# A change to a kernel

A Trainium2 kernel in raw Bass. Each change is traced through the code before it is run; then its result is given, and at the end why.

## The inputs

From the reference program:

~~~python
D_MODEL = 1024
BATCH = 1
SEQ = 256
DEPTH = 1
DEC_BATCH = 8
DEC_SEQ = 1
PAST_LEN = 2048
PAGE_SIZE = 128
HG_HEADS = 8
HG_KEY = 128
HG_VAL = D_MODEL // HG_HEADS
HG_KW = HG_HEADS * HG_KEY
HG_VW = HG_HEADS * HG_VAL
HG_CHUNK = 32
POOL_WINDOWS = (2, 4, 8, 16)
POOL_GROUPS = 4
POOL_W = D_MODEL
POOL_GW = POOL_W // POOL_GROUPS
POOL_BUF = 15
N_EXPERTS = 32
TOP_K = 4
D_FF = D_MODEL
SWIGLU_LIMIT = 7.0
SWIGLU_ALPHA = 1.702
MOE_BLOCK = 128
PLE_DIM = 256
EPS = 1e-6
IN_COLS = 2 * HG_KW + 2 * HG_VW + POOL_W + 2 * D_MODEL
kernel_name = "hgrn2_pool_gated_moe_ple_step"
_drawn_inputs = setup_inputs
def setup_inputs(seed: int = 0) -> dict:
    key = jax.random.key(seed)
    ks = iter(jax.random.split(key, 32))
    def nrm(shape, scale):
        return scale * jax.random.normal(next(ks), shape, jnp.float32)
    def gain(shape):
        return 1.0 + nrm(shape, 0.05)
    return {
        "x_prompt": nrm((BATCH, SEQ, D_MODEL), 1.0),
        "x_sample": nrm((DEC_BATCH, DEC_SEQ, D_MODEL), 1.0),
        "p_prompt": nrm((DEPTH, BATCH, SEQ, PLE_DIM), 1.0),
        "p_sample": nrm((DEPTH, DEC_BATCH, DEC_SEQ, PLE_DIM), 1.0),
        "state_hgrn": nrm((DEPTH, DEC_BATCH, HG_HEADS, HG_KEY, HG_VAL), 0.5),
        "state_pool": nrm((DEPTH, DEC_BATCH, POOL_BUF, POOL_W), 1.0),
        "g_mix": gain((DEPTH, D_MODEL)),
        "w_in": nrm((DEPTH, D_MODEL, IN_COLS), D_MODEL ** -0.5),
        "hg_lb_logits": nrm((DEPTH + 1, HG_KW), 0.1),
        "hg_norm": gain((DEPTH, HG_VAL)),
        "w_pool": nrm((DEPTH, POOL_GROUPS, POOL_GW, POOL_GW), POOL_GW ** -0.5),
        "pool_scale": gain((DEPTH, POOL_W)),
        "w_out": nrm((DEPTH, D_MODEL, D_MODEL), D_MODEL ** -0.5),
        "g_ffn": gain((DEPTH, D_MODEL)),
        "w_router": nrm((DEPTH, D_MODEL, N_EXPERTS), D_MODEL ** -0.5),
        "b_router": nrm((DEPTH, N_EXPERTS), 0.01),
        "w_gate": nrm((DEPTH, N_EXPERTS, D_MODEL, D_FF), D_MODEL ** -0.5),
        "b_gate": nrm((DEPTH, N_EXPERTS, D_FF), 0.01),
        "w_up": nrm((DEPTH, N_EXPERTS, D_MODEL, D_FF), D_MODEL ** -0.5),
        "b_up": nrm((DEPTH, N_EXPERTS, D_FF), 0.01),
        "w_down": nrm((DEPTH, N_EXPERTS, D_FF, D_MODEL), D_FF ** -0.5),
        "b_down": nrm((DEPTH, N_EXPERTS, D_MODEL), 0.01),
        "g_ple": gain((DEPTH, D_MODEL)),
        "w_ple_gate": nrm((DEPTH, D_MODEL, D_MODEL), D_MODEL ** -0.5),
        "w_ple_proj": nrm((DEPTH, PLE_DIM, D_MODEL), PLE_DIM ** -0.5),
        "g_final": gain((D_MODEL,)),
    }
def setup_inputs(seed=0):
    import zlib
    import numpy as np
    out = dict(_drawn_inputs(seed))
    spreads = {}
    factors = {'b_gate': 8.0, 'b_up': 8.0, 'b_down': 8.0, 'g_ple': 7.31}
    for name, (base, spread) in spreads.items():
        noise = np.random.default_rng([zlib.crc32(name.encode()), seed]).standard_normal(out[name].shape)
        drawn = base * np.exp(spread * noise) if base else spread * noise
        out[name] = __import__('jax').numpy.asarray(drawn.astype(out[name].dtype))
    for name, factor in factors.items():
        out[name] = (out[name] * factor).astype(out[name].dtype)
    return out
~~~

## The kernel

This version passes the check below. Parts that the changes do not touch are left out, as marked.

~~~python
from contextlib import ExitStack
import numpy as np
import concourse.bass as bass
from concourse import mybir
F32 = mybir.dt.float32
I32 = mybir.dt.int32
U32 = mybir.dt.uint32
ALU = mybir.AluOpType
ACT = mybir.ActivationFunctionType
AX_X = mybir.AxisListType.X
P = 128
D = 1024
SEQ = 256
NS = 8
T = SEQ + NS
# ... lines 16 to 21 stand in the diff
NCH = SEQ // CH
WINDOWS = (2, 4, 8, 16)
BUF = 15
NE = 32
TOPK = 4
CAP = 64
# ... lines 28 to 31 left out
EPS = 1e-6
FAR = 4096.0
HALF = 512
PLE = 256
GRAN = 2048
# ... lines 37 to 45 left out
NSLOT = 4
def bank_jobs():
    jobs = []
# ... lines 49 to 60 stand in the diff
    jobs.append((("os",), 7, "v"))
    jobs += [(("gT", c), c % 4, "v") for c in range(KD)]
    jobs += [(("gaT", c), c % 4, "a") for c in range(4)]
    for n in range(4):
        jobs.append((("score", n // 2, n % 2), 5 + n % 3, "v"))
# ... lines 66 to 93 left out
def build(nc, x_prompt, x_sample, p_prompt, p_sample, state_hgrn, state_pool, g_mix, w_in,
# ... lines 95 to 97 left out
    jobs = bank_jobs()
    order = {name: n for n, (name, _, _) in enumerate(jobs)}
    drainer = {name: e for name, _, e in jobs}
    drain_count, before = {}, {}
    seen, last = {"a": 0, "v": 0}, {}
    for name, bank, e in jobs:
        seen[e] += 1
        drain_count[name] = seen[e]
        before[name] = last.get(bank)
        last[bank] = name
    with ExitStack() as ctx:
        def sem(name):
            return ctx.enter_context(nc.semaphore(name))
        arena = ctx.enter_context(nc.sbuf_tensor("arena", [P, 53208], F32))
        bank = [ctx.enter_context(nc.psum_tensor(f"bank{n}", [P, HALF], F32)) for n in range(8)]
# ... lines 113 to 117 left out
        def view(start, floats, rows=P):
            return arena[0:rows, start:start + floats]
        R = take(NGRAN * GRAN)
        X = take(3 * D)
        HT = take(KD * T)
        HG = take(5 * KD * T)
        V = take(3 * D)
        OG = take(3 * D)
        BAND = take(4 * (144 + P))
        TMP = take(2 * HALF)
        G0 = take(D)
        G12 = take(2 * D)
        ident = view(take(P), P)
# ... lines 131 to 136 left out
        selw = view(take(32), 32).rearrange("p (g b) -> p g b", g=4)
        wr = view(take(KD * NE), KD * NE).rearrange("p (k e) -> p k e", k=KD)
        LB = take(8)
# ... lines 140 to 146 stand in the diff
        br_b = view(take(NE), NE)
        gple = view(take(KD), KD)
        gmix = view(take(KD), KD)
        gffn_4 = view(take(KD), KD)
        power = view(take(1), 1)
        stat = view(take(32), 32)
# ... lines 153 to 165 left out
        hT = heads(HT)
# ... lines 167 to 191 left out
        wpool = view(HG, 2048).rearrange("p (g k n) -> p g k n", g=4, k=2)
        wout = view(R + 8 * GRAN, 8192).rearrange("p (k n) -> p k n", k=KD)
        gran = [view(HG + (g - 8) * GRAN if 8 <= g < 12 else R + (g if g < 8 else g - 4) * GRAN, GRAN).rearrange(
            "p (j n) -> p j n", j=2) for g in range(RING)]
# ... lines 196 to 202 stand in the diff
        xT_e = view(G12, D)
        y_sb = sig_sb = act_sb = view(G12 + D, D)
        g_sb = actT = view(TMP, D)
        u_sb = view(G0, D)
# ... lines 207 to 238 left out
        s_pool = sem("pool_step")
# ... lines 240 to 242 left out
        s_x = [sem(f"x_tile{t}_loaded") for t in range(NT)]
# ... lines 244 to 246 left out
        ld = {n: sem(f"{n}_loaded") for n in names}
        s_rows = sem("normalised_rows_ready")
        s_sumsq = sem("squares_summed")
        s_sqs = sem("squares_of_sample_rows_summed")
        s_osq = sem("sample_output_rms_ready")
        s_lb = sem("lower_bound_ready")
# ... lines 253 to 273 left out
        s_used = sem("granule_used")
# ... lines 275 to 281 left out
        s_xTg = sem("turned_x_without_last_pair_times_gain")
        s_ust = sem("pooling_rows_stored")
# ... lines 284 to 289 stand in the diff
        s_actr = sem("activation_ready")
        s_xg = sem("gathered_rows_in_psum")
# ... lines 292 to 299 left out
        s_mixed = sem("combined_slice_added_to_turned_x")
# ... lines 301 to 308 left out
        s_dloop = sem("vector_step_in_expert")
        s_sq3 = sem("squares_before_gate_summed")
        s_r3 = sem("rms_before_gate_ready")
# ... lines 312 to 317 stand in the diff
        s_kept = sem("old_pool_rows_stored")
        s_out = sem("outputs_stored")
        n_out = [0]
        def fill_done(ins, name):
            ins.then_inc(filled, 1)
        def wait_filled(eng, name):
            eng.wait_ge(filled, order[name] + 1)
        def wait_drained(eng, name):
            eng.wait_ge(drained[drainer[name]], drain_count[name])
        def drain_done(ins, name):
            ins.then_inc(drained[drainer[name]], 1)
# ... lines 329 to 342 left out
        def halves(h):
            return slice(h * HALF, (h + 1) * HALF)
# ... lines 345 to 348 left out
        def piece(name):
            _, t, n = name
# ... lines 351 to 359 left out
        def turned_bank(name, dst, copy):
            _, t, half = name
            n = TS[t]
            ks_ = slice(4 * half, 4 * half + 4) if t < 2 else slice(0, KD)
            src = job_bank(name)[:, 0:(ks_.stop - ks_.start) * n].rearrange("p (k t) -> p k t", t=n)
# ... lines 365 to 373 left out
        def _(sp):
# ... lines 375 to 377 left out
            for c, (_, col) in enumerate(W_CHUNKS):
# ... lines 379 to 383 left out
                if c > 0:
                    sp.dma_start(w_slot[c % NSLOT], wi[:, :, col:col + HALF]).then_inc(s_w[c % NSLOT], 16)
            parts_4 = [w.rearrange("o e (g p j) n -> (o e) g p j n", j=4, p=P) for w in (w_gate, w_up, w_down)]
            ple_4 = w_ple_gate[0].rearrange("(g p j) n -> g p j n", j=4, p=P)
            def source(at_, e):
                n, m, g, one = at_ // 24, at_ // 8 % 3, at_ // 2 % 4, at_ % 2
                return parts_4[m][e + 2 * n + one, g // 2, :, 2 * (g % 2):2 * (g % 2) + 2]
            def load_first(at_, used):
                sp.wait_ge(s_used, used)
                if at_ in early:
                    sp.dma_start(early[at_], source(at_, 0)).then_inc(s_early[at_], 16)
                else:
                    sp.dma_start(gran[place_of(at_)], source(at_, 0)).then_inc(s_gr[place_of(at_)], 16)
            def load_twins(i, e, count):
                for at_ in range(count):
                    sp.wait_ge(s_used, 2 * NGRAN * i + 2 * at_ + 4)
                    sp.dma_start(twin[at_ % (RING // 2)], parts_4[at_ // 4 % 3][e + 2 * (at_ // 12) + at_ % 2, at_ // 2 % 2])\
                      .then_inc(s_twin[at_ % (RING // 2)], 16)
            def load_experts(i, e, ats=range(2 * NGRAN * PER)):
                for at_ in ats:
                    sp.wait_ge(s_used, 2 * NGRAN * i + at_ + 3)
                    sp.dma_start(gran[at_ % RING], source(at_, e)).then_inc(s_gr[at_ % RING], 16)
            def load_ple(blocks):
                used = NGRAN * NE * blocks + 3
                for g in range(4):
                    sp.wait_ge(s_used, used + g)
                    sp.dma_start(gran[g], ple_4[g // 2, :, 2 * (g % 2):2 * (g % 2) + 2]).then_inc(s_ple[g], 16)
                sp.wait_ge(s_used, used + 5)
                sp.dma_start(gfin_b, g_final.partition_broadcast(P)).then_inc(ld["gfin"], 16)
            def store_y(r):
                for n, (dst, src) in enumerate(((y_prompt[0, toks(0), :], yout[:, 0, :]),
# ... lines 415 to 417 left out
                    if n == 2:
                        sp.wait_ge(s_yout_a, r + 1)
                    else:
                        sp.wait_ge(s_yout, 3 * r + (1, 2, 0, 3)[n])
                    sp.dma_start(dst, src).then_inc(s_out, 16)
                sp.wait_ge(s_out, 16 * (4 * r + 4))
            wait_filled(sp, ("o", 1, 1))
            sp.dma_start(wpool, w_pool[0].rearrange("g (k p) n -> p g k n", p=P)).then_inc(ld["wpool"], 16)
            sp.wait_ge(s_stst, 16)
            for k in range(4):
                sp.dma_start(wout[:, 2 * k:2 * k + 2], w_out[0].rearrange("(k p) n -> p k n", p=P)[
                    :, 2 * k:2 * k + 2]).then_inc(ld["wout"], 16)
# ... lines 430 to 450 stand in the diff
            load_twins(PAIRS - PER, NE - 2 * PER, NGRAN)
            load_experts(PAIRS - PER, NE - 2 * PER, range(2 * NGRAN, 2 * NGRAN * PER - 2))
            for j in range(2):
                for one in range(2):
                    at_ = 2 * NGRAN * PER - 2 + one
                    sp.wait_ge(s_used, 2 * NGRAN * (PAIRS - PER) + at_ + 3)
                    done = s_gr[at_ % RING] if j else s_half[one]
                    sp.dma_start(gran[at_ % RING][:, j, :], source(at_, NE - 2 * PER)[:, j, :]).then_inc(done, 16)
# ... lines 459 to 468 left out
        def _(pool):
            chain = [0]
            def step(ins):
                chain[0] += 1
                ins.then_inc(s_pool, 1)
                pool.wait_ge(s_pool, chain[0])
# ... lines 475 to 479 left out
            pool.memset(stat, 0.0).then_inc(s_const, 1)
# ... lines 481 to 496 left out
            for g, w in enumerate(WINDOWS):
# ... lines 498 to 502 left out
                step(pool.affine_select(out=m, in_=m, compare_op=ALU.is_ge, fill=0.0, base=-(BUF + 1 - w),
                                        pattern=[[-BUF, 8]], channel_multiplier=1))
                step(pool.affine_select(out=m, in_=m, compare_op=ALU.is_ge, fill=0.0, base=BUF - 1,
                                        pattern=[[BUF, 8]], channel_multiplier=-1))
            pool.memset(dm8[:, 0, 0:1], 1.0).then_inc(s_const, 1)
            wait_filled(pool, ("hT", 2, 0))
            for t in range(NT):
                for c in range(2):
                    ins = pool.tensor_copy(by_fours(v[lanes(t), t, :])[:, c], every_fourth(x[lanes(t), t, :])[:, c])
                step(ins)
            for t in range(NT):
# ... lines 514 to 516 left out
            for b in range(NS):
                pool.dma_start(s0[:, b], state_hgrn[0, b].rearrange("h k v -> k h v")).then_inc(ld["s0"], 16)
# ... lines 519 to 534 left out
            pool.dma_start(bufrows[0:NS * BUF], rows_of).then_inc(ld["bufrows"], 16)
# ... lines 536 to 540 left out
            for r in range(4):
                rows = slice(r * NE, (r + 1) * NE)
                pool.dma_start(bias_gu[rows], (b_gate, b_up)[r // 2][0][:, halves(r % 2)]).then_inc(ld["bias"], 16)
                pool.dma_start(bias_dd[rows], b_down[0][:, halves(r % 2)]).then_inc(ld["bdown"], 16)
# ... lines 545 to 547 left out
            for r in range(4):
                rows = slice(r * NE, (r + 1) * NE)
                step(pool.tensor_copy(esel[rows].rearrange("p (e c) -> p e c", e=2),
                                      ident[rows, r * NE:r * NE + 2].unsqueeze(2).to_broadcast([NE, 2, CAP])))
            for r in range(4):
                rows = slice(r * NE, (r + 1) * NE)
# ... lines 554 to 560 stand in the diff
                for n, t in enumerate((0, 2, 1)):
                    pool.wait_ge(s_sq3, 3 * r1 + n + 1)
# ... lines 563 to 569 stand in the diff
                    for c in range(1, parts_):
                        more_ = stat[lanes(t), first + c:first + c + 1]
                        pool.wait_ge(s_sqf, 6 * r1 + n + c)
# ... lines 573 to 578 stand in the diff
                finish(1)
        @block.tensor
        def _(pe):
            def begin(name):
                if before[name]:
                    wait_drained(pe, before[name])
            def turn_half_rows(tag, src, t, half, n_used=0):
# ... lines 586 to 588 left out
                for j, k in enumerate(ks_):
                    ins = pe.transpose(job_bank(name)[:, j * n:(j + 1) * n], src[0:n, t, k * P:(k + 1) * P],
                                       ident[0:n, 0:n])
                    if n_used and k != ks_[-1]:
                        n_used -= 1
                        ins.then_inc(s_used, 1)
                fill_done(ins, name)
                return n_used
            def turn_rows(tag, src, ready, n_used=0, tiles=range(NT)):
                for t in tiles:
                    pe.wait_ge(*ready(t))
                    for half in range(2 if t < 2 else 1):
                        n_used = turn_half_rows(tag, src, t, half, n_used)
            def keep_warm(n, out, width=256):
                for _ in range(n):
                    pe.matmul(out[:, 0:width], ident, x[:, 0, 0:width], start=True, stop=True)
            def wait_turned(tag, tiles=range(NT)):
# ... lines 606 to 638 left out
            def sample_rows(kind, chunks):
# ... lines 640 to 645 left out
                for k in range(KD):
                    for j in range(4):
                        c, at_ = chunks[j // per], width * (j % per)
                        ins = pe.matmul(job_bank(name)[32 * j:32 * j + NS, 0:width], hT[:, k, toks(2)],
                                        w_slot[c % NSLOT][:, k, at_:at_ + width], start=(k == 0), stop=(k == KD - 1))
                        if k == KD - 1:
                            fill_done(ins, (kind, "s", j))
# ... lines 653 to 666 stand in the diff
                begin(("q", h))
            for k in range(KD):
                pe.wait_ge(s_w0[k // 2], 16)
# ... lines 670 to 674 left out
            for kind in ("q", "f"):
                for h in range(4 if kind == "q" else 0, H):
                    c = chunk_no[(kind, h // 4)]
                    wait_chunk(c)
                    begin((kind, h))
                    for k in range(KD):
                        ins = pe.matmul(job_bank((kind, h))[:, 0:T],
# ... lines 682 to 692 stand in the diff
            begin(("os",))
            pe.wait_ge(s_qm, 1)
            pe.wait_ge(ld["s0"], 16 * NS)
# ... lines 696 to 923 left out
            def hp(one):
                return slice(CAP * one, CAP * one + CAP)
# ... lines 926 to 954 left out
            def pair(i0, n, opening=False, late=False, biased=False, last=False, project_tiles=False, alone=False, twins=False,
                     next_twins=False):
                i = i0 + n
                n_used = 2 if twins else 1
                def granules(m, g, n=n, twins=twins):
                    for one in range(2):
                        at_ = 2 * NGRAN * n + 8 * m + 2 * g + one
                        if twins:
                            at_ = NGRAN * n + 4 * m + g // 2 * 2 + one
                            pe.wait_ge(s_twin[at_ % (RING // 2)], i0 * (16 * 2 * NGRAN // RING) - 48 + 16 * (at_ // (RING // 2) + 1))
                            yield twin[at_ % (RING // 2)][:, 2 * (g % 2):2 * (g % 2) + 2]
                        elif isinstance(i0, int) and i0 == 0 and at_ in early:
                            pe.wait_ge(s_early[at_], 16)
                            yield early[at_]
                        elif isinstance(i0, int) and i0 == 0:
                            place = place_of(at_)
                            pe.wait_ge(s_gr[place], 16 if at_ < FIRST else 16 * ((at_ - FIRST) // RING + 2))
                            yield gran[place]
                        elif isinstance(i0, int):
                            pe.wait_ge(s_gr[at_ % RING], 16 * (first_loads[at_ % RING] + (at_ - 2 * NGRAN) // RING + 1))
                            yield gran[at_ % RING]
                        else:
                            once = first_loads[at_ % RING] + last_loads[at_ % RING]
                            pe.wait_ge(s_gr[at_ % RING], (i0 - PAIRS) * (16 * 2 * NGRAN // RING) + 16 * (once + at_ // RING + 1))
                            yield gran[at_ % RING]
                def products(m, out, src, first, steps=range(4)):
                    for g in steps:
# ... lines 982 to 990 left out
                        if late and m == 1 and g == 3:
                            pe.wait_ge(s_mixed, 8 * (i + 1))
                            turn_embeddings()
                        if project_tiles and m == 1 and g == 0:
                            pe.wait_ge(ld["wproj"], 16)
                            pe.wait_ge(s_mixed, 8 * (i + 1))
                            project(2, 0)
# ... lines 998 to 1003 stand in the diff
                            for one in range(2):
                                pe.wait_ge(s_half[one], 16)
                        else:
                            w = list(granules(m, g))
                        for j in range(2):
# ... lines 1009 to 1011 left out
                            for c in range(2):
                                if halved and j == 1 and c == 1:
                                    ins.then_inc(s_yh, 1)
                                for one in range(2):
# ... lines 1016 to 1019 left out
                                    if m == 1 and k == 0 and c == 0 and one == 0:
                                        ins.then_inc(s_used, n_used)
                                    if j == 1 and c == 1 and not (g == 3 and one == 1) and (g % 2 or not twins):
                                        ins.then_inc(s_used, n_used)
# ... lines 1024 to 1030 left out
                def turn_combination(out):
                    pe.wait_ge(s_ohw, i + 1)
                    for t in range(NT):
                        ins = pe.transpose(out[:, toks(t)], ohw[lanes(t), t, :], ident[lanes(t), lanes(t)])
                        if t == 0:
                            ins.then_inc(s_used, n_used)
# ... lines 1037 to 1199 left out
        def _(act):
            def copy_out(name, dst, src):
                wait_filled(act, name)
                drain_done(act.activation(dst, src, ACT.Copy), name)
# ... lines 1204 to 1213 left out
            def sum_squares(src, dst, s):
                chain[0] += 1
                act.activation(dst, src, ACT.Square, accum_out=s).then_inc(s_act, 1)
            def squares(scratch, count, tiles=range(NT)):
                for t in tiles:
                    if count == 0:
                        act.wait_ge(s_x[t], 16)
                    else:
                        wait_drained(act, ("x1", t, pieces(t)[-1]))
                    s = stat[lanes(t), 4 * count + t:4 * count + t + 1]
                    sum_squares(x[lanes(t), t, :], scratch(t)[lanes(t)], s)
                    rms(s, D, s_sumsq)
# ... lines 1226 to 1246 stand in the diff
                wait_filled(act, name)
                for k in range(4):
                    ins = act.activation(hT[:, k, toks(t)], job_bank(name)[:, k * P:(k + 1) * P], ACT.Copy,
                                         scale=gmix[:, k:k + 1])
# ... lines 1251 to 1256 stand in the diff
            for h in range(H):
                wait_filled(act, ("f", h))
                drain_done(act.activation(fh[:, h, :], job_bank(("f", h))[:, 0:T], ACT.Sigmoid), ("f", h))
# ... lines 1260 to 1274 left out
            def merge_gate_blocks(blocks):
                for c in blocks:
# ... lines 1277 to 1282 left out
                    drain_done(act.activation(sig[(c + KD) % 3], job_bank(name)[:, 0:T], ACT.Sigmoid), name)
# ... lines 1284 to 1396 left out
            def finish(r):
                first = 3 if r else 0
# ... lines 1399 to 1437 left out
                act.wait_ge(s_fin, 3 * (1 if r else 0) + 3)
                act.wait_ge(s_xog, (1 if r else 0) + 1)
                act.activation(yout[:, 1, halves(0)], pgs[:, 1, halves(0)], ACT.Copy,
                               scale=stat[:, 18:19]).then_inc(s_yout_a, 1)
# ... lines 1442 to 1462 left out
        def _(dve):
            chain = [0]
            def step(ins):
                chain[0] += 1
                ins.then_inc(s_dve, 1)
                dve.wait_ge(s_dve, chain[0])
            def copy_out(name, dst, src):
                wait_filled(dve, name)
                drain_done(dve.tensor_copy(dst, src), name)
            def turned(tag, dst, tiles=range(NT)):
                for t in tiles:
                    for half in range(2 if t < 2 else 1):
                        name = (tag, t, half)
                        if drainer[name] == "v":
                            turned_bank(name, dst, copy_out)
            dve.wait_ge(s_const, 1)
# ... lines 1479 to 1504 stand in the diff
            step(dve.tensor_tensor(lb, l0, m, ALU.mult))
            step(dve.tensor_scalar(omlb, lb, -1.0, 1.0, ALU.mult, ALU.add))
            tmask = view(TMP, SEQ)
            step(dve.memset(tmask, 1.0))
            dve.memset(tmask[:, 0:SEQ:CH], 0.0)
            for h in range(H):
                dve.wait_ge(s_sig, h + 1)
                drain_done(dve.tensor_tensor(qh[:, h, :], job_bank(("q", h))[:, 0:T], qh[:, h, :], ALU.mult), ("q", h))
# ... lines 1513 to 1536 left out
            def gate_blocks(blocks):
                for c in blocks:
                    dve.wait_ge(s_gsg, c + 1)
                    drain_done(dve.tensor_tensor(GT[:, c, :], job_bank(("gT", c))[:, 0:T], sig[c % 3], ALU.mult), ("gT", c))
            def merge_gate_blocks(blocks):
                for c in blocks:
                    wait_drained(dve, ("gT", c))
# ... lines 1544 to 1551 stand in the diff
            for j in range(4):
                copy_out(("v", "s", j), v[0:NS, 2, cols(2, j)], bank[4][32 * j:32 * j + NS, 0:256])
            copy_out(("v", 1, 1), v[:, 1, halves(1)], job_bank(("v", 1, 1))[:, :])
# ... lines 1555 to 1562 left out
            drain_done(ins, name)
            def new_state(b):
                dve.wait_ge(s_decay, b + 1)
                dve.wait_ge(s_spread[b % 3], 16 * (b // 3 + 1))
                for h in range(H):
                    ins = dve.scalar_tensor_tensor(s0[:, b, h, :], spread[b % 3][:, h * P:(h + 1) * P],
                                                   ks[:, h, b:b + 1], s0[:, b, h, :], ALU.mult, ALU.add)
                ins.then_inc(s_snew, 1)
# ... lines 1571 to 1577 stand in the diff
            for t in range(2):
                for half in range(2):
                    name = ("score", t, half)
                    wait_filled(dve, name)
                    drain_done(dve.copy_predicated(score[:, 2 * t + half, :].rearrange("p (h c) -> p h c", h=4),
# ... lines 1583 to 1585 left out
            def head_norm(t, half):
# ... lines 1587 to 1594 left out
                drain_done(ins, name)
            dve.wait_ge(s_snst, 16 * NS)
            for t in range(2):
                for half in range(2):
                    for c in range(4):
# ... lines 1600 to 1611 left out
                        drain_done(ins, name)
# ... lines 1613 to 1625 left out
            for g, w in enumerate(WINDOWS):
                two, src, shift = slice(2 * g, 2 * g + 2), uT[:, 2 * g:2 * g + 2], 1
                for n in range(g + 1):
# ... lines 1629 to 1631 left out
                    src, shift = sums[n % 2], 2 * shift
# ... lines 1633 to 1770 left out
            dve.tensor_reduce(wdn, hit.rearrange("p t k e -> p t e k"), AX_X, ALU.add).then_inc(s_rt, 1)
# ... lines 1772 to 1783 left out
            drain_done(dve.tensor_scalar(flag, stat[0:1, 16:17], CAP + 0.5, None, ALU.is_gt), ("rank",))
# ... lines 1785 to 1789 left out
            def pair(i, first=False, last=False):
# ... lines 1791 to 1801 left out
                dve.wait_ge(s_gsig, i + 1)
                dve.tensor_tensor(g_sb, g_sb, sig_sb, ALU.mult).then_inc(s_dloop, 1)
                if first:
# ... lines 1805 to 1818 stand in the diff
                    dve.wait_ge(s_aT, 2 * i + c + 1)
                    dve.tensor_copy(actT[:, halves(c)], bank[4 + c][:, :]).then_inc(s_aTs, 1)
                dve.wait_ge(s_y, i + 1)
                dve.tensor_copy(half_by_fours(y_sb[:, halves(1)]), half_every_fourth(bank[1 if last else 3][:, :])).then_inc(s_ys, 2 if last else 1)
                if last:
                    for k in range(KD):
                        src = bank[(2 + k) % 8][:, 0:T]
# ... lines 1826 to 1829 left out
                        dve.tensor_tensor(xt[:, k, :], src, xt[:, k, :], ALU.add).then_inc(s_mixed, 1)
                    finish("")
                else:
                    for k in range(KD):
                        src = bank[4 + k % 4][:, 0:T]
# ... lines 1835 to 1839 left out
                        ins.then_inc(s_mixed, 1)
                    dve.wait_ge(s_mixed, 8 * (i + 2))
            def finish(r):
                r1 = 1 if r else 0
                def rows_of_x(t):
                    for half in range(2):
                        name = ("xr" + r, t, half)
                        wait_filled(dve, name)
                        drain_done(dve.tensor_copy(half_every_fourth(xo[lanes(t), t, halves(half)]),
                                                   half_by_fours(job_bank(name)[lanes(t), :])), name)
                def final(t, w, n):
# ... lines 1851 to 1853 left out
                    dve.tensor_tensor(xo[lanes(t), t, w], xo[lanes(t), t, w], o, ALU.add).then_inc(s_xfin, 1)
                def scale(t, w, c):
                    dve.wait_ge(s_fin, 3 * r1 + (1, 3, 2)[t])
# ... lines 1857 to 1861 left out
                dve.wait_ge(s_r3, 4 * r1 + 3)
# ... lines 1863 to 1865 left out
                dve.wait_ge(ld["gfin"], 32 if r else 16)
# ... lines 1867 to 1870 left out
                scale(2, slice(0, D), 14)
                final(1, halves(0), 0)
                dve.wait_ge(s_xfin, 6 * r1 + 4)
                dve.tensor_tensor(pgs[:, 1, halves(0)], xo[:, 1, halves(0)], gfin_b[:, halves(0)], ALU.mult)\
# ... lines 1875 to 1880 stand in the diff
                pair(i)
            pair(PAIRS - 1, last=True)
# ... lines 1883 to 1895 left out
def kernel(**inputs):
# ... lines 1897 to 1900 left out
    for name in _INS:
        a = np.ascontiguousarray(inputs[name])
        arrays[f"in_{name}_dram"] = a
        args.append(nc.dram_tensor(f"in_{name}_dram", a.shape, mybir.dt.from_np(a.dtype), kind="ExternalInput").ap())
    for i, shape in enumerate(_OUTS):
        args.append(nc.dram_tensor(f"out_{i}_dram", shape, F32, kind="ExternalOutput").ap())
# ... lines 1907 to 1909 left out
~~~

## The check

Each version is built for the chip and then run in the instruction-level simulator with its race detector on. The run must end, and the outputs must be finite and agree with the reference within bounds. A version can fail by a data race, a semaphore race, a deadlock, NaN or inf, wrong values, a read of memory that it has not written, or a refusal by the build. The simulator fills memory that was never written with NaN and refuses most reads of bytes that still belong to an earlier tile.

## Change 1, to the kernel above

~~~diff
--- before.py
+++ after.py
@@ -16,6 +16,7 @@
 TS = (P, P, NS)
 NT = len(TS)
 ORD = (2, 0, 1)
+FRONT = (0, 2, 1)
 KD = D // P
 H = 8
 CH = 32
@@ -49,12 +50,11 @@
     def chunk(kind, n, pair, drains):
         for t in range(2):
             jobs.append(((kind, n, t), 2 * pair + t, drains[t]))
-    jobs += [(("hT", 0, 0), 0, "a"), (("lb",), 7, "v"), (("hT", 0, 1), 1, "v")]
-    jobs += [(("hT", 1, 0), 2, "a"), (("hT", 1, 1), 3, "v"), (("hT", 2, 0), 4, "v")]
+    jobs += [(("lb",), 7, "v"), (("hT", 0, 0), 0, "a"), (("hT", 0, 1), 1, "v"), (("hT", 2, 0), 4, "v")]
+    jobs += [(("hT", 1, 0), 2, "a"), (("hT", 1, 1), 3, "v")]
     for kind, drain in (("q", "v"), ("f", "a")):
         for h in range(H):
             jobs.append(((kind, h), h % 4, drain))
-    jobs.append((("gf",), 5, "v"))
     chunk("v", 0, 0, "av")
     jobs += [(("v", "s", j), 4, "v") for j in range(4)]
     chunk("v", 1, 1, "av")
@@ -140,7 +140,6 @@
         lb = view(LB, 8)
         omlb = view(take(8), 8)
         lgin = view(OG, P)
-        gain_rows = view(OG + 3 * P, P)
         lbt = view(take(32), 32)
         PS = take(P)
         pscale, hgn = view(PS, KD), view(PS + KD, 1)
@@ -196,7 +195,7 @@
         twin = [view(HG + (g - 4) * 2 * GRAN if 4 <= g < 6 else R + (g if g < 4 else g - 2) * 2 * GRAN, 2 * GRAN).rearrange(
             "p (j n) -> p j n", j=4) for g in range(RING // 2)]
         early = {n: view(start, GRAN).rearrange("p (j n) -> p j n", j=2) for n, start in (
-            (7, TMP), (17, V + D), (18, HG + 8192), (19, OG), (20, OG + GRAN))}
+            (7, TMP), (10, OG), (13, OG + GRAN), (16, V + D), (19, HG + 8192))}
         wproj = view(V + D, 2048).rearrange("p (k n) -> p k n", k=2)
         bias_gu = view(V, HALF)
         bias_dd = view(V + HALF, HALF)
@@ -284,6 +283,7 @@
         s_pooled = sem("pooled_rows_ready")
         s_gate = sem("gate_sums_ready")
         s_up = sem("up_sums_ready")
+        s_uph = sem("first_half_of_last_up_sums_ready")
         s_gclip = sem("gate_clipped")
         s_gsig = sem("gate_sigmoid_ready")
         s_uclip = sem("up_clipped")
@@ -312,6 +312,7 @@
         s_xfin = sem("x_final")
         s_sqf = sem("final_squares_summed")
         s_fin = sem("final_rms_ready")
+        s_part = sem("first_two_thirds_of_last_final_squares_summed")
         s_xog = sem("final_rows_times_gain")
         s_yout = sem("y_ready")
         s_yout_a = sem("first_half_of_last_tile_ready")
@@ -430,21 +431,21 @@
             for at_ in range(3):
                 load_first(at_, 8)
             wait_drained(sp, ("oT", 1, 1))
-            for at_ in (12, 13, 14, 15, 16, 19, 20):
+            for at_ in (10, 13, 14, 15, 17, 18, 20):
                 load_first(at_, 8)
             sp.wait_ge(s_osq, 1)
             load_first(7, 8)
             sp.wait_ge(s_ust, 32)
-            for at_ in (3, 4, 5, 6, 17):
+            for at_ in (3, 4, 5, 6, 16):
                 load_first(at_, 12)
-            for at_ in (8, 9, 10, 11, 18):
+            for at_ in (8, 9, 11, 12, 19):
                 load_first(at_, 18)
             holder = {place_of(at_): at_ for at_ in range(FIRST) if at_ not in early}
             for at_ in range(FIRST, 2 * NGRAN * PER):
                 load_first(at_, 19 + holder[place_of(at_)])
                 holder[place_of(at_)] = at_
                 if at_ == 37:
-                    sp.wait_ge(s_used, 19 + 17)
+                    sp.wait_ge(s_used, 19 + 16)
                     sp.dma_start(wproj, w_ple_proj[0].rearrange("(k p) n -> p k n", p=P)).then_inc(ld["wproj"], 16)
             with sp.Fori(1, PAIRS // PER - 1) as q:
                 load_twins(PER * q, 2 * PER * q, NGRAN * PER)
@@ -554,7 +555,7 @@
                 step(pool.tensor_copy(eis[rows, 0:NBLK * NE].rearrange("p (b e) -> p b e", e=NE),
                                       ident[rows, rows].unsqueeze(1).to_broadcast([NE, NBLK, NE])))
             pool.memset(eis[:, NBLK * NE:NTAB], 0.0).then_inc(s_esel, 1)
-            pool.wait_ge(s_used, 19 + 20)
+            pool.wait_ge(s_used, 19 + 13)
             pool.dma_start(ptok[:, 0:2, :], p_prompt[0, 0].rearrange("(t p) d -> p t d", p=P)).then_inc(ld["ptok"], 16)
             pool.dma_start(ptok[0:NS, 2, :], p_sample[0, :, 0, :]).then_inc(ld["ptok"], 16)
             def finish(r1):
@@ -563,7 +564,7 @@
                     s = stat[lanes(t), 8 + t:9 + t]
                     step(pool.tensor_scalar(s, s, EPS, None, ALU.add))
                     pool.tensor_tensor(s, s, power[lanes(t)], ALU.pow).then_inc(s_r3, 1)
-                for t, first, n, parts_ in ((0, 12, 1, 2), (2, 14, 3, 1), (1, 16, 4, 3)):
+                for t, first, n, parts_ in ((0, 12, 1, 2), (2, 14, 3, 1)):
                     s = stat[lanes(t), first:first + 1]
                     pool.wait_ge(s_sqf, 6 * r1 + n)
                     step(pool.tensor_scalar(s, s, EPS, None, ALU.add))
@@ -573,6 +574,10 @@
                         step(pool.tensor_tensor(more_, more_, s, ALU.add))
                         s = more_
                     pool.tensor_tensor(s, s, power[lanes(t)], ALU.pow).then_inc(s_fin, 1)
+                pool.wait_ge(s_sqf, 6 * r1 + 4)
+                step(pool.tensor_scalar(stat[:, 16:17], stat[:, 16:17], EPS, None, ALU.add))
+                pool.wait_ge(s_sqf, 6 * r1 + 5)
+                pool.tensor_tensor(stat[:, 17:18], stat[:, 17:18], stat[:, 16:17], ALU.add).then_inc(s_part, 1)
             finish(0)
             more = pool.value_load(flag)
             with pool.If(more > 0):
@@ -653,14 +658,15 @@
             pe.wait_ge(s_const, 1)
             for _ in range(12):
                 pe.matmul(bank[6][:, 0:P], ident, ident, start=True, stop=True)
-            for t, half in ((0, 0), (0, 1), (1, 0), (1, 1), (2, 0)):
-                pe.wait_ge(s_rows, t + 1)
+            pe.wait_ge(ld["lbin"], 16)
+            pe.wait_ge(ld["gmix"], 16)
+            pe.wait_ge(ld["pscale"], 16)
+            pe.wait_ge(ld["hgn"], 16)
+            fill_done(pe.transpose(bank[7][:, 0:33], lgin[0:33, :], ident[0:33, 0:33]), ("lb",))
+            for t, half in ((0, 0), (0, 1), (2, 0), (1, 0), (1, 1)):
+                pe.wait_ge(s_rows, FRONT.index(t) + 1)
                 turn_half_rows("hT", htok, t, half)
-                if (t, half) == (0, 0):
-                    pe.wait_ge(ld["lbin"], 16)
-                    pe.wait_ge(ld["gmix"], 16)
-                    fill_done(pe.transpose(bank[7][:, 0:24], lgin[0:24, :], ident[0:24, 0:24]), ("lb",))
-            for _ in range(3):
+            for _ in range(2):
                 pe.matmul(bank[6][:, 0:P], ident, ident, start=True, stop=True)
             wait_turned("hT")
             for h in range(4):
@@ -682,11 +688,6 @@
                                         w_slot[c % NSLOT][:, k, (h % 4) * P:(h % 4 + 1) * P], hT[:, k, :],
                                         start=(k == 0), stop=(k == KD - 1))
                     fill_done(ins, (kind, h))
-            begin(("gf",))
-            pe.wait_ge(ld["pscale"], 16)
-            pe.wait_ge(ld["hgn"], 16)
-            ins = pe.transpose(bank[5][:, 8:9 + KD], gain_rows[0:KD + 1, :], ident[0:KD + 1, 0:KD + 1])
-            fill_done(ins, ("gf",))
             chunk("v", 0)
             sample_rows("v", (4, 5))
             chunk("v", 1)
@@ -998,6 +999,23 @@
                         if project_tiles and m == 1:
                             for half in ((), (0,), (1, 2), (3,))[g]:
                                 project(half // 2, half % 2)
+                        if last and m == 1 and g >= 2:
+                            pe.wait_ge(s_mixed, 8 * (i + 1))
+                            keep_warm(2, bank[6])
+                        if last and (m, g) == (1, 3):
+                            w = list(granules(m, g))
+                            for c in range(2):
+                                for j in range(2):
+                                    k = 2 * g + j
+                                    for one in range(2):
+                                        ins = pe.matmul(out[c][hp(one), :],
+                                                        src[:, k * P + CAP * one:k * P + CAP * one + CAP],
+                                                        w[one][:, j, halves(c)], start=False, stop=(k == KD - 1))
+                                        if c == 1 and j == 1 and one == 0:
+                                            ins.then_inc(s_used, n_used)
+                                if c == 0:
+                                    ins.then_inc(s_uph, 1)
+                            continue
                         halved = last and (m, g) == (2, 3)
                         if halved:
                             w = [gran[(2 * NGRAN * PER - 2 + one) % RING] for one in range(2)]
@@ -1226,21 +1244,15 @@
             act.dma_start(x[0:NS, 2, :], x_sample[:, 0, :]).then_inc(s_x[2], 16)
             act.dma_start(lgin[16:24, :], g_mix.rearrange("o (k p) -> (o k) p", p=P)).then_inc(ld["gmix"], 16)
             act.dma_start(lgin[0:16, :], hg_lb_logits.rearrange("d (h k) -> (d h) k", k=P)).then_inc(ld["lbin"], 16)
-            act.dma_start(gple.rearrange("p (g j) -> p g j", j=4),
-                          g_ple[0].rearrange("(g p j) -> p g j", p=P, j=4)).then_inc(ld["gple"], 16)
+            act.dma_start(lgin[24:32, :], pool_scale.rearrange("o (k p) -> (o k) p", p=P)).then_inc(ld["pscale"], 16)
+            act.dma_start(lgin[32:33, :], hg_norm).then_inc(ld["hgn"], 16)
             act.wait_ge(s_const, 1)
             act.activation(stat[:, 31:32], eps, ACT.Sqrt)
-            squares(lambda t: view(TMP, D), 0, range(2))
+            squares(lambda t: view(TMP, D), 0, (0,))
             act.wait_ge(s_sqs, 1)
             act.activation(stat[0:NS, 2:3], stat[0:NS, 2:3], ACT.Sqrt, bias=eps[0:NS], scale=1.0 / D)\
                .then_inc(s_sumsq, 1)
-            act.dma_start(gain_rows[KD:KD + 1], hg_norm).then_inc(ld["hgn"], 16)
-            act.dma_start(gain_rows[0:KD], pool_scale.rearrange("o (k p) -> (o k) p", p=P)).then_inc(ld["pscale"], 16)
-            act.dma_start(br_b, b_router.partition_broadcast(P)[:, 0, :]).then_inc(ld["br"], 16)
-            act.dma_start(wr.rearrange("p (g j) e -> p g j e", j=4),
-                          w_router[0].rearrange("(g p j) e -> p g j e", p=P, j=4)).then_inc(ld["wr"], 16)
-            act.dma_start(gffn_4.rearrange("p (g j) -> p g j", j=4),
-                          g_ffn[0].rearrange("(g p j) -> p g j", p=P, j=4)).then_inc(ld["gffnr"], 16)
+            squares(lambda t: view(TMP, D), 0, (1,))
             wait_drained(act, ("lb",))
             for t in range(2):
                 name = ("hT", t, 0)
@@ -1251,6 +1263,13 @@
                 drain_done(ins, name)
             act.wait_ge(s_lb, 1)
             act.activation(lbt[:, 0:16], lbt[:, 0:16], ACT.Exp).then_inc(s_lbe, 1)
+            act.dma_start(br_b, b_router.partition_broadcast(P)[:, 0, :]).then_inc(ld["br"], 16)
+            act.dma_start(wr.rearrange("p (g j) e -> p g j e", j=4),
+                          w_router[0].rearrange("(g p j) e -> p g j e", p=P, j=4)).then_inc(ld["wr"], 16)
+            act.dma_start(gffn_4.rearrange("p (g j) -> p g j", j=4),
+                          g_ffn[0].rearrange("(g p j) -> p g j", p=P, j=4)).then_inc(ld["gffnr"], 16)
+            act.dma_start(gple.rearrange("p (g j) -> p g j", j=4),
+                          g_ple[0].rearrange("(g p j) -> p g j", p=P, j=4)).then_inc(ld["gple"], 16)
             for h in range(H):
                 wait_filled(act, ("q", h))
                 act.activation(qh[:, h, :], job_bank(("q", h))[:, 0:T], ACT.Sigmoid).then_inc(s_sig, 1)
@@ -1479,26 +1498,28 @@
             dve.wait_ge(s_x[2], 16)
             step(dve.tensor_tensor(htok[0:NS, 2, :], x[0:NS, 2, :], x[0:NS, 2, :], ALU.mult))
             dve.tensor_reduce(stat[0:NS, 2:3], htok[0:NS, 2, :], AX_X, ALU.add).then_inc(s_sqs, 1)
-            for t in range(NT):
-                dve.wait_ge(s_sumsq, t + 1)
+            for n, t in enumerate(FRONT):
+                dve.wait_ge(s_sumsq, n + 1)
                 s = stat[lanes(t), t:t + 1]
                 step(dve.reciprocal(s, s))
                 dve.tensor_scalar(htok[lanes(t), t, :], x[lanes(t), t, :], s, None, ALU.mult).then_inc(s_rows, 1)
-            l0, l1, m = lbt[:, 0:8], lbt[:, 8:16], lbt[:, 16:24]
-            wait_filled(dve, ("lb",))
-            dve.tensor_copy(gmix, bank[7][:, 16:24])
-            drain_done(dve.tensor_copy(lbt[:, 0:16], bank[7][:, 0:16]), ("lb",))
+                if n == 0:
+                    wait_filled(dve, ("lb",))
+                    dve.tensor_copy(gmix, bank[7][:, 16:24])
+                    dve.tensor_copy(view(PS, KD + 1), bank[7][:, 24:33])
+                    drain_done(dve.tensor_copy(lbt[:, 0:16], bank[7][:, 0:16]), ("lb",))
             wait_drained(dve, ("lb",))
-            step(dve.tensor_tensor(m, l0, l1, ALU.max))
-            dve.tensor_tensor(l0, l0, m, ALU.subtract)
-            dve.tensor_tensor(l1, l1, m, ALU.subtract).then_inc(s_lb, 1)
-            for t, half in ((0, 1), (1, 1), (2, 0)):
+            for t, half in ((0, 1), (2, 0), (1, 1)):
                 name, n = ("hT", t, half), TS[t]
                 ks_ = slice(4 * half, 4 * half + 4) if t < 2 else slice(0, KD)
                 wait_filled(dve, name)
                 drain_done(dve.tensor_tensor(hT[:, ks_, toks(t)], job_bank(name)[:, 0:(ks_.stop - ks_.start) * n].rearrange(
                     "p (k t) -> p k t", t=n), gmix[:, ks_].unsqueeze(2).to_broadcast([P, ks_.stop - ks_.start, n]),
                     ALU.mult), name)
+            l0, l1, m = lbt[:, 0:8], lbt[:, 8:16], lbt[:, 16:24]
+            step(dve.tensor_tensor(m, l0, l1, ALU.max))
+            dve.tensor_tensor(l0, l0, m, ALU.subtract)
+            dve.tensor_tensor(l1, l1, m, ALU.subtract).then_inc(s_lb, 1)
             dve.wait_ge(s_lbe, 1)
             step(dve.tensor_tensor(m, l0, l1, ALU.add))
             step(dve.reciprocal(m, m))
@@ -1544,8 +1565,6 @@
                     wait_drained(dve, ("gaT", c))
                     dve.scalar_tensor_tensor(GT[:, c, :], sig[(c + KD) % 3], hgn, GT[:, c, :], ALU.mult, ALU.mult)\
                        .then_inc(s_gaf, 1)
-            wait_filled(dve, ("gf",))
-            copy_out(("gf",), view(PS, KD + 1), bank[5][:, 8:9 + KD])
             dve.wait_ge(ld["gffnr"], 16)
             dve.wait_ge(s_regrouped, 1)
             copy_out(("v", 0, 1), v[:, 1, halves(0)], job_bank(("v", 0, 1))[:, :])
@@ -1571,7 +1590,6 @@
             for b in range(NS):
                 new_state(b)
                 gate_blocks([b])
-            wait_drained(dve, ("gf",))
             merge_gate_blocks(range(4))
             dve.wait_ge(s_sczero, 1)
             dve.wait_ge(s_const, 2)
@@ -1805,14 +1823,27 @@
                     wait_drained(dve, ("wT",))
                     dve.memset(stat[:, 20:21], 0.0).then_inc(s_mixed, 8)
                     dve.wait_ge(s_esel, 1)
-                dve.wait_ge(s_up, i + 1)
-                for c in range(2):
+                def clip_up(c):
                     dve.tensor_scalar(u_sb[:, halves(c)], bank[2 + c][:, :], LIMIT, -LIMIT, ALU.min, ALU.max).then_inc(s_uclip, 1)
-                dve.wait_ge(s_dloop, i + 1)
-                for c in range(2):
+                def activate(c):
                     dve.wait_ge(s_uclip, 2 * i + c + 1)
                     dve.scalar_tensor_tensor(by_fours(act_sb)[:, c], every_fourth(u_sb)[:, c], 1.0, every_fourth(g_sb)[:, c],
                                              ALU.add, ALU.mult).then_inc(s_actr, 1)
+                if last:
+                    dve.wait_ge(s_dloop, i + 1)
+                    dve.wait_ge(s_uph, 1)
+                    clip_up(0)
+                    activate(0)
+                    dve.wait_ge(s_up, i + 1)
+                    clip_up(1)
+                    activate(1)
+                else:
+                    dve.wait_ge(s_up, i + 1)
+                    clip_up(0)
+                    clip_up(1)
+                    dve.wait_ge(s_dloop, i + 1)
+                    activate(0)
+                    activate(1)
                 if not last:
                     select_experts(i + 1)
                 for c in range(2):
@@ -1875,6 +1906,9 @@
                    .then_inc(s_xog, 1)
                 final(1, gate_cols(1, 1), 1)
                 final(1, gate_cols(1, 2), 2)
+                dve.wait_ge(s_part, r1 + 1)
+                dve.wait_ge(s_sqf, 6 * r1 + 6)
+                dve.tensor_scalar(stat[:, 18:19], stat[:, 18:19], stat[:, 17:18], -0.5, ALU.add, ALU.mult).then_inc(s_fin, 1)
                 scale(1, halves(1), 18)
             pair(0, first=True)
             with dve.Fori(1, PAIRS - 1) as i:
~~~

### Trace

1. The hunks, in order.
- `FRONT = (0, 2, 1)` is added. `bank_jobs` puts `lb` first and `hT 2,0` before `hT 1,*`, and drops `gf` (bank 5).
- `gain_rows` is gone; its rows move into `lgin[24:33]`.
- `early` is remapped from 7,17,18,19,20 to 7,10,13,16,19. The `load_first` lists and two `s_used` thresholds follow.
- New semaphores are `s_uph` and `s_part`.
- Pool `finish` no longer computes the last rms. It prepares stat columns 16 and 17, and Vector finishes column 18.
- PE turns `lb` first with 33 rows, then hT in the new order. The `gf` transpose is removed.
- The last pair adds `keep_warm` on bank 6 and a c-outer up product at (1,3).
- Act and Vector front ends are reordered, and some DMAs move later.
- Vector's clip and activate are split for the last pair.
- Vector adds a `tensor_scalar` that increments `s_fin`.

2. Job numbers. The order is lb 0, hT00 1, hT01 2, hT20 3, hT10 4, hT11 5. PE fills lb, 00, 01, 20, 10, 11, so `filled` agrees. Vector drains lb 1, 01 2, 20 3, 11 4, and its code loops `((0, 1), (2, 0), (1, 1))` after lb. Act drains 00 then 10. The counts agree.

3. Sums of squares. Act increments `s_sumsq` for tile 0, then for the sample tile after `s_sqs`, then for tile 1. Vector takes n=0 with t=0, n=1 with t=2, n=2 with t=1. PE waits `FRONT.index(t) + 1`, that is 1, 2, 3. These match. Could there be a deadlock with the `lb` wait inside n == 0? PE turns lb after four loads and the identity, with no need of rows, so the wait ends.

4. lb transpose. `bank[7][:, 0:33]` comes from `lgin[0:33, :]` and a 33x33 identity. Rows 0-15, 16-23, 24-31 and 32 are loaded, and all four semaphores are waited. Vector copies 16:24 to gmix, 24:33 to `view(PS, KD + 1)` (8 scales and hgn) and 0:16 to lbt. The last copy carries the drain. The Trainium skill (VectorE page) says DRAIN does not make a same-engine read after write safe, so gmix and PS need an edge. gmix is written two Vector instructions earlier and `wait_drained(dve, ("lb",))` follows a later instruction of the same queue. ACT and DVE are strict FIFO, and that completion comes after the earlier copies. Act scales by gmix only after `wait_drained(act, ("lb",))`. Closed. Removing `gf` and both its waits leaves no printed wait on it.

5. Does the pool's `wait_filled(pool, ("hT", 2, 0))` still cover its work? It used to mean `filled >= 6`, all hT fills. It now means `filled >= 4`, reached with only `s_rows >= 2`. The pool then copies `x[lanes(t), t, :]` into `v` for t = 0, 1, 2. Tile 1's load is waited by Act only in `squares(..., (1,))`, which nothing below `filled = 4` requires. The printed lines give no edge from `s_x[1]` to this copy. Whether `htok` shares V, and whether an earlier pool wait covers tile 1, stands in left-out lines. This remains a possible race; it is not settled by the printed code.

6. lbt steps. `m` is formed by a `step`, then two subtracts, with `s_lb` on the second. Act takes exp after `s_lb`, and Vector waits `s_lbe`. Act issues hT00 and hT10 drains before `s_lb`; Vector's hT11 needs only PE. There is no cycle.

7. Early granules. The ordinary ones below 21 used to be 0-6, 8-16; now they are 0-6, 8, 9, 11, 12, 14, 15, 17, 18, 20. Both sets have 16 members. By position, the first list used to hold positions 11-15 (12..16) and now holds 11-15 (14,15,17,18,20). The third used to hold 7-10 (8..11) and now holds 7-10 (8,9,11,12). That fits a `place_of` that counts non-early granules; its body is left out. OG and OG+GRAN stay in the first list (10, 13), V+D in the second (16), HG+8192 in the third (19).

8. Releases. `load_first(at_, 19 + holder)` shows that granule h is free at 19 + h. `wproj` over V+D waits 19 + 16 for granule 16. `ptok` waits 19 + 13, covering 10 and 13 in OG. Both hold.

9. Last pair, PE. In the (1,3) branch, k is 6 and 7, with `stop` at 7. The order over c differs, but each bank receives the same products. `s_used` rises once, at c=1, j=1, one=0, which is what the old condition gave for g=3. `s_uph` is on the c=0, j=1, one=1 matmul, after which bank 2 is complete; matmuls complete in program order by the Trainium skill (TensorE page). Vector reads bank 2 while PE writes bank 3, which are different banks. `keep_warm` writes bank 6 after `s_mixed >= 8 * (i + 1)`, when the previous pair's combination banks 4-7 have been read.

10. Last pair, Vector. `s_dloop >= i + 1` comes before `s_uph >= 1`. `clip_up(0)` raises `s_uclip` to 2i+1 and `activate(0)` waits 2i+1; the second half waits 2i+2. `s_dloop` comes from the gate multiply, which does not need up sums. No cycle.

11. Final rms counts. Pool increments `s_fin` for tiles 0 and 2, giving 1 and 2. It then adds EPS to column 16 at `s_sqf` 4, adds 16 to 17 at `s_sqf` 5, and increments `s_part`. Vector waits `s_part >= r1 + 1` and `s_sqf >= 6 * r1 + 6`, then raises `s_fin` to 3. The third increment follows the pool's two through `s_part`, so its order is fixed. Vector's `scale(1, ...)` and Act's copy both wait 3.

12. Final rms value. For tiles 0 and 2 the pool still does `tensor_tensor(s, s, power[lanes(t)], ALU.pow)`, an inverse root of mean square plus EPS. The removed tile 1 entry `(1, 16, 4, 3)` did the same on column 18. The replacement is `dve.tensor_scalar(stat[:, 18:19], stat[:, 18:19], stat[:, 17:18], -0.5, ALU.add, ALU.mult)`. It computes (s18 + s17) * -0.5. With a total of 4.0 the needed factor is 0.5, while this gives -2.0; at 1.0 it gives -0.5 in place of 1.0. The result is finite and of the wrong sign for every row.

13. Does anything repair it? Act uses `scale=stat[:, 18:19]` directly in the Copy for `yout[:, 1, halves(0)]`, and `scale(1, halves(1), 18)` names the same column. The store of tile 1 then carries rows 128-255 of y_prompt with a negative factor. No later printed line takes a root or flips the sign.

14. Weighing. The wrong operation in the last rms is certain on every schedule and alters a whole tile of the output. The pool's shortened wait in step 5 would be met earlier if it is a true race, but its decisive lines are left out. The other counters, banks and releases close. The forecast is finite but wrong values in tile 1 of the prompt output, from `ALU.mult` where a power of -0.5 is needed.

Verdict before the run: it gives wrong values (chance of passing: 2 in 100).

### Result

The version failed with a data race.

~~~text
RaceCondition: Single-core race (core 0)
READ(arena) without proper synchronization with prior op WRITE(arena) that updates x_tile1_loaded to 16, but this READ only waited on x_tile1_loaded >= 0. The prior op is SDMA packets on HWDGE queue of SP (qSPDynamicHW) engines 0,1,2,3,4,5,6,7,8,9,10,11,12,13,14,15 (#1 on engine 0).
Prior Instruction I-53 :  SP DMACopy out=[dt.float32@arena_set+25600:[[53208, 128], [1, 1024]]] in=[dt.float32@in_x_prompt_dram_set+131072:[[1024, 128], [1, 1024]]] queue=qSPDynamicHW mode=Copy oob_is_err=True cce_op=AluOpType.bypass single_packet=False ant_dge_precooked=True  update:S[x_tile1_loaded]+=16
Current Instruction I-839 :  PL TensorCopy wait:S[pool_step]>=31 out=[dt.float32@arena_set+41344:[[53208, 128], [1, 128], [128, 4]]] in=[dt.float32@arena_set+25600:[[53208, 128], [1, 512]]] 
~~~

## Trying a fix

Step 5 found it: I-839, the pool's copy into `v`, waited only on `x_tile1_loaded` >= 0 against I-53's update to 16. A repair must wait for the new last turn, `hT 1,1`, which also covers any sharing with `htok`. Step 12's `ALU.mult` becomes `ALU.pow`.

~~~diff
--- before.py
+++ after.py
@@ -507,5 +507,5 @@
                                         pattern=[[BUF, 8]], channel_multiplier=-1))
             pool.memset(dm8[:, 0, 0:1], 1.0).then_inc(s_const, 1)
-            wait_filled(pool, ("hT", 2, 0))
+            wait_filled(pool, ("hT", 1, 1))
             for t in range(NT):
                 for c in range(2):
@@ -1909,5 +1909,5 @@
                 dve.wait_ge(s_part, r1 + 1)
                 dve.wait_ge(s_sqf, 6 * r1 + 6)
-                dve.tensor_scalar(stat[:, 18:19], stat[:, 18:19], stat[:, 17:18], -0.5, ALU.add, ALU.mult).then_inc(s_fin, 1)
+                dve.tensor_scalar(stat[:, 18:19], stat[:, 18:19], stat[:, 17:18], -0.5, ALU.add, ALU.pow).then_inc(s_fin, 1)
                 scale(1, halves(1), 18)
             pair(0, first=True)
~~~

The pool again waits for `filled` >= 6. That count needs `s_rows` 3, hence `s_sumsq` 3 and the load of tile 1, and no turn waits for the pool's copy, so no cycle appears. The power restores the inverse root in column 18. The remaining risks are Vector's power form and a hidden race in left-out lines, such as the new `keep_warm` calls; neither has a printed sign against it. Chance of passing: 85 in 100.

The patched version was refused by the build.

~~~text
DOES NOT COMPILE: (TensorScalarPtr: I-6808)Source Kernel "kernel:"File "kernel.py",line 1911 [INTERNAL_ERROR] [NCC_IXCG864] ISA check failed
 6# 0x00005640FB7F859B in bin/walrus_driver
[cut]
~~~

### A second try, on top of the first

The first try fell short: the build refused it before a run, so whether the race is gone stays untested. `TensorScalarPtr` I-6808, line 1911, matches the patched Vector line: the changed file's last hunk puts that `tensor_scalar` there. It takes its first scalar from `stat[:, 17:18]`, then -0.5, with `ALU.add, ALU.pow`. The run that raced had `ALU.mult` in that place and passed the build, so the power form likely fails the ISA check. The value still has to be (s18 + s17) to the power -0.5. The pool already forms its roots as a `tensor_tensor` with `power`, which builds. The repair lets the pool finish column 18 that way after `s_part` and `s_sqf` 6; the early partial sum stays. Vector's `scale` and Act already wait `s_fin` 3.

~~~diff
--- before.py
+++ after.py
@@ -579,4 +579,8 @@
                 pool.wait_ge(s_sqf, 6 * r1 + 5)
                 pool.tensor_tensor(stat[:, 17:18], stat[:, 17:18], stat[:, 16:17], ALU.add).then_inc(s_part, 1)
+                pool.wait_ge(s_part, r1 + 1)
+                pool.wait_ge(s_sqf, 6 * r1 + 6)
+                step(pool.tensor_tensor(stat[:, 18:19], stat[:, 18:19], stat[:, 17:18], ALU.add))
+                pool.tensor_tensor(stat[:, 18:19], stat[:, 18:19], power[lanes(1)], ALU.pow).then_inc(s_fin, 1)
             finish(0)
             more = pool.value_load(flag)
@@ -1907,7 +1911,4 @@
                 final(1, gate_cols(1, 1), 1)
                 final(1, gate_cols(1, 2), 2)
-                dve.wait_ge(s_part, r1 + 1)
-                dve.wait_ge(s_sqf, 6 * r1 + 6)
-                dve.tensor_scalar(stat[:, 18:19], stat[:, 18:19], stat[:, 17:18], -0.5, ALU.add, ALU.pow).then_inc(s_fin, 1)
                 scale(1, halves(1), 18)
             pair(0, first=True)
~~~

Every instruction form used for column 18 already stands in the pool's code, so the build should accept it. `s_fin` still rises three times a round, now all on the pool, and the third follows `s_sqf` 6, which needs only Vector's earlier `final` calls, so no cycle arises. The repaired `hT 1,1` wait is untested. A race hidden behind the first one, in `keep_warm` or the remapped granules, is the larger risk. Chance of passing: 85 in 100.

The patched version passed the check.

The pass shows that the patched version builds, runs without a reported race and gives values within bounds; it was not run on a chip. The patch cures both faults, giving up Vector's finish of column 18. No run tested either hunk alone. `s_x[1]` at 16 would also order the read of x. Whether the write to `v` needs the last turn as well, because `htok` may share its bytes, rests on left-out lines. "needs only Vector's earlier `final` calls" is unproved: the lines raising `s_sqf` are left out.

## Why change 1 failed

The deciding rule is in the message and in the Trainium skill's DMA page: data has landed only once the full completion count is waited for. Before the change the sample turn was the last of the six front-end fills, so the same wait implied Act's wait on tile 1. Nothing orders the pool after the load, so a chip could copy stale rows of x into `v` if the load is late (not run).

The second fault's rule is arithmetic: a product with -0.5 is not an inverse root, which takes the power -0.5 or a square root and a reciprocal. The build refused Vector's power form there, without naming which part of it fails.

The trace in hindsight. Step 5 found the place, the fall from 6 to 4 and the absent edge from `s_x[1]`. Step 14 went wrong: it put the value fault first because it is "certain on every schedule" and treated the race as open. The copy stands in the front end and the rms at the very end. A missing edge is a fault of the program's waits, not of a lucky schedule.

Step 8 also closed too much: `ptok`'s place is not printed, so "Both hold" was unproved for it.

Step 12 reads the second fault correctly, though the first failing run reported only the race and no run with the value fault alone is shown.

To carry over. When a change reorders jobs behind a counting semaphore, recompute the threshold of every unchanged wait on that semaphore, and check which loads and which earlier uses that count still implies for each buffer touched after it. A race that the run reaches stops it before the outputs are compared, so it is reported ahead of a wrong value.
